# A change to a kernel

A Trainium2 kernel in raw Bass. Each change is traced through the code before it is run; then its result is given, and at the end why.

## The inputs

From the reference program:

~~~python
D_MODEL = 1024
BATCH = 1
SEQ = 512
DEPTH = 2
SC_WIDTH = D_MODEL // 2
SC_KERNEL = 3
MLA_HEADS = 8
MLA_NOPE = 64
MLA_ROPE = 32
MLA_V = 64
MLA_Q_RANK = 384
MLA_KV_RANK = 256
ROPE_BASE = 10000.0
Q_BLOCK = 128
IN_COLS = 3 * SC_WIDTH + MLA_Q_RANK + MLA_KV_RANK + MLA_ROPE
MIX_WIDTH = SC_WIDTH + MLA_HEADS * MLA_V
CONF_KERNEL = 31
CONF_WIDTH = D_MODEL
D_FF = 4 * D_MODEL
N_EVEN = (DEPTH + 1) // 2
N_ODD = DEPTH // 2
EPS = 1e-6
DEPTH_2 = 1
CHUNK = 64
N_META = 16
D_MIX = D_MODEL
D_ATTN = D_MIX // 2
HEAD_DIM = 64
N_HEADS = D_ATTN // HEAD_DIM
D_POOL = D_MIX - D_ATTN
POOL_WINDOWS = (2, 4, 8, 16)
N_POOL_GROUPS = len(POOL_WINDOWS)
POOL_GROUP_DIM = D_POOL // N_POOL_GROUPS
D_IN = 3 * D_ATTN + N_HEADS + D_POOL
D_FF_2 = ((8 * D_MODEL + 3 * 256 - 1) // (3 * 256)) * 256
_drawn_inputs = setup_inputs
def setup_inputs(seed=0):
    out = dict(first_inputs(seed))
    for name, value in second_inputs(seed + 1).items():
        if name != "x":
            out[name + "_2"] = value
    return out
def setup_inputs(seed=0):
    import zlib
    import numpy as np
    out = dict(_drawn_inputs(seed))
    spreads = {}
    factors = {'even_q_norm': 8.0,
     'even_kv_norm': 8.0,
     'odd_b_pw1': 4.906,
     'odd_b_dw': 2.672,
     'odd_ln_b': 5.287,
     'odd_b_pw2': 3.254,
     'meta_tokens_2': 3.384,
     'norm1_w_2': 3.858,
     'q_norm_w_2': 8.0,
     'k_norm_w_2': 8.0,
     'norm2_w_2': 3.206}
    for name, (base, spread) in spreads.items():
        noise = np.random.default_rng([zlib.crc32(name.encode()), seed]).standard_normal(out[name].shape)
        drawn = base * np.exp(spread * noise) if base else spread * noise
        out[name] = __import__('jax').numpy.asarray(drawn.astype(out[name].dtype))
    for name, factor in factors.items():
        out[name] = (out[name] * factor).astype(out[name].dtype)
    return out
~~~

## The kernel

This version passes the check below. Parts that the changes do not touch are left out, as marked.

~~~python
from contextlib import ExitStack
import numpy as np
import concourse.bass as bass
from concourse import mybir
F32 = mybir.dt.float32
F32R = mybir.dt.float32r
I32 = mybir.dt.int32
ALU = mybir.AluOpType
ACT = mybir.ActivationFunctionType
AX = mybir.AxisListType
P = 128
D = 1024
S = 512
KT = D // P
EPS = 1e-6
NEG = -1e30
RING = 4
SLOTS = 8
SCW = 512
# ... lines 20 to 26 stand in the diff
DVE_TAPS = 18
POOL_TAPS = TAPS - PE_TAPS - DVE_TAPS
FF = 4096
CHUNK = 16
NCHUNK = FF // P // CHUNK
META = 16
# ... lines 33 to 35 left out
DECAY_DMAS = HEADS * 2 * 2
# ... lines 37 to 52 left out
BLOCK0, TILE0 = {}, {}
NBLK = NTILE = 0
for _name, _b, _t in _PHASES:
    BLOCK0[_name], TILE0[_name] = NBLK, NTILE
    NBLK += _b
    NTILE += _t
_JOBS = [("x0", KT, D), ("q_lat", 3, QR), ("kv_lat", 2, KVR), ("meta", 1, D), ("m1", KT, D), ("x1", KT, D),
         ("m2", KT, D), ("x2", KT, D), ("ln", KT, D), ("m3", KT, D), ("x3", KT, D), ("m4", KT, D),
         ("x4", KT, D), ("x5", KT, D)]
JOB = {name: i for i, (name, _, _) in enumerate(_JOBS)}
SSQ_ADDS = [sum(t - (name[0] == "x") for name, t, _ in _JOBS[:i + 1]) for i in range(len(_JOBS))]
JOB_D = [d for _, _, d in _JOBS]
OPERANDS = ["x0", "x1", "x2", "ln", "x3", "x4", "x5"]
# ... lines 66 to 75 stand in the diff
for _i, _x in enumerate(PW1):
    PW1_TILE[_x] = _i
    PW1_BLOCK[_x] = _b
    _b += 1
# ... lines 80 to 86 stand in the diff
    with ctx:
        def sb(name, shape, dt=F32):
            return ctx.enter_context(nc.sbuf_tensor(name, shape, dt))
        def sem(name):
            return ctx.enter_context(nc.semaphore(name))
        KB = 1024
# ... lines 93 to 98 left out
        XH = sb("XH", [P, KT, S], F32R)
        XL = sb("XL", [P, KT, S], F32R)
        tmp = sb("tmp", [P, 2, S])
        sqb = sb("sqb", [P, 2, S])
# ... lines 103 to 122 left out
        A = nc.lookup_mloc(arena).addr
        MA = nc.lookup_mloc(m_area).addr
        QH = at("QH", A, 0, [P, HEADS, S], F32R)
        QL = at("QL", A, 16 * KB, [P, HEADS, S], F32R)
        KH = at("KH", A, 32 * KB, [P, HEADS, S], F32R)
        KL = at("KL", A, 48 * KB, [P, HEADS, S], F32R)
# ... lines 129 to 134 left out
        LH = at("LH", A, 64 * KB, [P, 5, S], F32R)
        LL = at("LL", A, 74 * KB, [P, 5, S], F32R)
        trig = at("trig", A, 84 * KB, [P, 2, S])
        y_conv = at("y_conv", MA, 0, [P, 4, S])
        rope_h = at("rope_h", MA, 8 * KB, [P, 2, S], F32R)
        rope_l = at("rope_l", MA, 12 * KB, [P, 2, S], F32R)
        prob = at("prob", MA, 0, [P, 4, S])
        PL = at("PL", MA, 8 * KB, [P, 2, 4, 2 * P], F32R)
        M = at("M", MA, 0, [P, KT, S])
        pos_i = at("pos_i", MA, 0, [P, S], I32)
        ang = at("ang", MA, 2 * KB, [P, S])
# ... lines 146 to 149 left out
        U = at("U", A, 0, [P, 2, UW])
# ... lines 151 to 163 left out
        P2H = at("P2H", A, 54 * KB, [P, 2, 5, 2 * P], F32R)
        P2L = at("P2L", A, 64 * KB, [P, 2, 5, 2 * P], F32R)
# ... lines 166 to 178 left out
        PS = ctx.enter_context(nc.psum_tensor("PS", [P, 8, S], F32))
        STAT, RB, HB, META_BANK = 4, 5, 6, 7
# ... lines 181 to 197 left out
        blocks_done = sem("blocks_done")
# ... lines 199 to 211 left out
        angles = sem("angles")
        trig_done = sem("trig_done")
# ... lines 214 to 222 stand in the diff
        inv_sum, p_done = sem("inv_sum"), sem("p_done")
        t_done, ph_done, pl_done, pv_done = sem("t_done"), sem("ph_done"), sem("pl_done"), sem("pv_done")
# ... lines 225 to 235 left out
        heads_done = sem("heads_done")
# ... lines 237 to 242 left out
        UNITS = HEADS * 4
# ... lines 244 to 258 left out
        def _(sp):
# ... lines 260 to 283 left out
            sp.wait_ge(rope_done, 1)
            for src, dst in ((rope_h, KH), (rope_l, KL)):
                by_parity = dst[:].bitcast(F32).rearrange("p (h two) s -> p two h s", two=2)
                for half in range(2):
                    for odd in range(2):
                        row = (0 if odd else NOPE) + half * HALF
                        sp.dma_start(by_parity[row:row + HALF, odd],
                                     src[0:HALF, half].bitcast(F32).unsqueeze(1).broadcast_to((HALF, HEADS // 2, S))
# ... lines 292 to 303 stand in the diff
                for r, cum in ((0, cum_h), (1, cum_l)):
                    for a in range(4):
# ... lines 306 to 315 left out
        def _(pool):
# ... lines 317 to 325 left out
            for half in range(2):
                rows = slice(half * HD, (half + 1) * HD)
                pool.wait_ge(consts, 6 + half)
                pool.memset(headones[rows, rows], 1.0).then_inc(consts, 1)
            def lo_range(a, b):
                def lo(n):
                    pool.wait_ge(w_hi, n + 1)
                    pool.tensor_tensor(wl[:, n % RING], raw[:, n % RING], wh[:, n % RING].bitcast(F32),
                                       ALU.subtract).then_inc(w_lo, 1)
                while a % RING:
                    lo(a)
                    a += 1
                if b // RING > a // RING:
                    with pool.Fori(a // RING, b // RING, 1) as g:
                        for j in range(RING):
                            pool.wait_ge(w_hi, g * RING + (j + 1))
                            pool.tensor_tensor(wl[:, j], raw[:, j], wh[:, j].bitcast(F32), ALU.subtract).then_inc(w_lo, 1)
                for n in range(max(a, b // RING * RING), b):
                    lo(n)
            def zero_rows(parts, blocks, before):
                pool.wait_ge(w_lo, blocks)
                for i, t in enumerate(parts):
                    pool.memset(t[:].bitcast(F32).rearrange("p (h two) s -> p two h s", two=2)[32:64, 1],
                                0.0).then_inc(rows_zero, 1)
                    pool.wait_ge(rows_zero, before + i + 1)
# ... lines 351 to 359 left out
            def add_squares(entry):
                before = SSQ_ADDS[JOB[entry]] - (KT - 1)
                for k in range(1, KT):
# ... lines 363 to 365 left out
                    pool.tensor_tensor(ssq[:], ssq[:], sqb[:, k % 2], ALU.add).then_inc(ssq_adds, 1)
            for n in range(3):
                pool.wait_ge(w_hi, n + 1)
                pool.tensor_tensor(wl[:, n], raw[:, n], wh[:, n].bitcast(F32), ALU.subtract).then_inc(w_lo, 1)
# ... lines 370 to 379 stand in the diff
            add_squares("x1")
            lo_range(BLOCK0["mlp0_up0"] + 4, n0 + 4)
            add_squares("x2")
            done = n0 + 4
            def lo_to(n):
                nonlocal done
                for i in range(done, n):
                    pool.wait_ge(w_hi, i + 1)
                    pool.tensor_tensor(wl[:, i % RING], raw[:, i % RING], wh[:, i % RING].bitcast(F32),
                                       ALU.subtract).then_inc(w_lo, 1)
                done = max(done, n)
# ... lines 391 to 397 left out
            def add_sum(j):
# ... lines 399 to 401 left out
                    pool.tensor_tensor(sum1[:], sum1[:], conv[:, j], ALU.add).then_inc(sum1_done, 1)
                else:
# ... lines 404 to 423 stand in the diff
            add_squares("x3")
            lo_range(BLOCK0["mlp1_up0"] + 4, BLOCK0["w_in_2"] + 4)
            add_squares("x4")
            lo_range(BLOCK0["w_in_2"] + 4, BLOCK0["w_out_2"] + 4)
            normalise(1)
            lo_range(BLOCK0["w_out_2"] + 4, BLOCK0["ffn_up"] + 4)
            add_squares("x5")
            lo_range(BLOCK0["ffn_up"] + 4, NBLK)
        NCONST = 8
        @block.scalar
        def _(sc):
            chain = [0]
            def step(ins):
                chain[0] += 1
                ins.then_inc(act, 1)
                sc.wait_ge(act, chain[0])
            def hi(n):
# ... lines 441 to 444 left out
                if n >= RING:
                    sc.wait_ge(blocks_done, n - RING + 1)
                sc.activation(wh[:, j], raw[:, j], ACT.Copy).then_inc(w_hi, 1)
            def hi_range(a, b):
# ... lines 449 to 452 left out
                if rounds > 1:
                    g0 = a // RING
                    with sc.Fori(g0, g0 + rounds, 1) as g:
                        for j in range(RING):
                            sc.wait_ge(raw_in[j], g * 16 + 16)
                            sc.wait_ge(blocks_done, g * RING + (j - RING + 1))
                            sc.activation(wh[:, j], raw[:, j], ACT.Copy).then_inc(w_hi, 1)
# ... lines 460 to 470 left out
            def keep_r2(entry):
                sc.wait_ge(rb_done, JOB[entry] + 1)
                sc.activation(r2[:], PS[:, RB], ACT.Copy).then_inc(r2_done, 1)
            def operand(entry):
                o = OPN[entry]
                for k in range(KT):
# ... lines 477 to 482 left out
                    sc.activation(XH[:, k], X[:, k], ACT.Copy, scale=ENTRY_GAIN[entry](k)).then_inc(xh, 1)
# ... lines 484 to 491 left out
                    sc.activation(sqb[:, k % 2], X[:, k], ACT.Square).then_inc(squares, 1)
# ... lines 493 to 501 left out
            sc.activation(ident_r[:], ident[:], ACT.Copy).then_inc(consts_r, 1)
            sc.activation(mask_r[:], hexp[:, 0], ACT.Copy).then_inc(consts_r, 1)
# ... lines 504 to 521 left out
            hi_range(15, BLOCK0["up_q"] + 4)
            ev = [0]
            def ev_copy(dst, src, **kw):
                ev[0] += 1
                sc.activation(dst, src, ACT.Copy, **kw).then_inc(ev_hi, 1)
            def heads_hi(dst, phase, t, done):
                b = (TILE0[phase] + t + (2 if phase == "up_q" else 0)) % 4
                sc.wait_ge(blocks_done, done)
                ev_copy(dst[0:NOPE, 2 * t], PS[0:NOPE, b])
                ev_copy(dst[NOPE:P, 2 * t + 1], PS[NOPE:P, b])
# ... lines 532 to 537 stand in the diff
            heads_hi(QH, "up_q", 2, nq + 3)
            heads_hi(QH, "up_q", 3, nq + 3)
            hi(nq + 6)
            for t in range(4):
                heads_hi(KH, "up_kn", t, BLOCK0["up_kn"] + 1)
            hi(nq + 7)
            for t in range(4):
# ... lines 545 to 552 stand in the diff
                for s in range(UNITS + 6):
                    if s < UNITS:
# ... lines 555 to 560 stand in the diff
                    u = s - 3
                    if 0 <= u < UNITS:
                        pair, q = u // 2, slice(P * (u % 2), P * (u % 2) + P)
                        if pair >= 2:
                            sc.wait_ge(pv_done, U0 // 2 + pair - 1)
# ... lines 566 to 573 stand in the diff
                            sc.activation(P2H[0:META, pair % 2, 4, q], small, ACT.Copy).then_inc(act, 1)
                            sc.activation(P2H[:, pair % 2, 0:i + 1, q], main, ACT.Copy).then_inc(ph_done, 1)
                            chain[0] += 1
# ... lines 577 to 584 stand in the diff
                                      ACT.Copy).then_inc(yh_done, 1)
            attention(0)
            nw = BLOCK0["w_out"]
            hi_range(nq + 9, nw + 8 + 4)
# ... lines 589 to 601 left out
            for i, (kind, j) in enumerate(PW1):
                if kind == "g":
                    sc.wait_ge(gate_z, j + 1)
                    sc.activation(sqb[:, 0], tmp[:, 1], ACT.Sigmoid, bias=col("b_pw1", KT + j)).then_inc(gate_s, 1)
                    sc.wait_ge(u_done, j + 1)
                    if j >= 2:
                        sc.wait_ge(blocks_done, n0 + PW1_BLOCK[("c", j - 2)] + 1)
                    sc.activation(UH[:, j % 2], U[:, j % 2], ACT.Copy).then_inc(uh_done, 1)
                    for t in range(POOL_TAPS):
                        if t == 0:
                            if j >= 2:
                                sc.wait_ge(conv_done, j - 1)
                            dst = acc_p[:, j % 2]
                        else:
                            if j:
                                sc.wait_ge(pool_taps, (j - 1) * (POOL_TAPS - 1) + t)
                            dst = tapped[:, t - 1]
# ... lines 619 to 625 stand in the diff
            for k in range(KT):
                sc.wait_ge(centred, k + 1)
                if k >= 2:
                    sc.wait_ge(ssq_adds, SSQ_ADDS[JOB["x2"]] + k - 1)
                sc.activation(sqb[:, k % 2], conv[:, k], ACT.Square).then_inc(squares, 1)
            root("ln")
            for k in range(KT):
# ... lines 633 to 635 left out
                sc.activation(sqb[:, k % 2], tmp[:, k % 2], ACT.Silu, bias=col("ln_b", k)).then_inc(ln_s, 1)
                sc.wait_ge(ln_s, k + 1)
                sc.activation(XH[:, k], sqb[:, k % 2], ACT.Copy).then_inc(xh, 1)
# ... lines 639 to 660 left out
            def pool_operand(t):
                sc.wait_ge(pooled_done, t + 1)
                sc.activation(pool_h[:, t], pooled[:, t], ACT.Copy).then_inc(pool_hi, 1)
# ... lines 664 to 674 left out
            sc.wait_ge(act, chain[0])
# ... lines 676 to 698 left out
            for t in range(4):
                sc.wait_ge(blocks_done, n0 + 18)
# ... lines 701 to 706 left out
            sc.wait_ge(blocks_done, BLOCK0["ffn_up"])
# ... lines 708 to 714 left out
            def silu(pair):
                sc.wait_ge(gate_z, pair + (KT + 1))
                sc.activation(sqb[:, 0], tmp[:, 0], ACT.Silu).then_inc(gate_s, 1)
# ... lines 718 to 720 left out
            with sc.Fori(1, HT2 // 2, 1) as g:
                for j in range(RING):
# ... lines 723 to 725 left out
                    sc.wait_ge(blocks_done, n - RING + 1)
                    sc.activation(wh[:, slot], raw[:, slot], ACT.Copy).then_inc(w_hi, 1)
# ... lines 728 to 731 left out
        def _(v):
            chain = [0]
            def step(ins):
                chain[0] += 1
                ins.then_inc(dve, 1)
                v.wait_ge(dve, chain[0])
            def sig(ins, s, n):
                ins.then_inc(s, 1)
                v.wait_ge(s, n)
            def tt(out, a, b, op):
                return v.tensor_tensor(out, a, b, op)
# ... lines 743 to 748 left out
            def f(ap):
                return ap.bitcast(F32)
# ... lines 751 to 763 left out
            def operand(entry):
                o, r = OPN[entry], R2N[entry]
                def update(k):
# ... lines 767 to 769 left out
                    tt(X[:, k], X[:, k], tmp[:, k % 2], ALU.add).then_inc(x_new, 1)
                def split(k):
                    v.wait_ge(xh, KT * o + k + 1)
                    stt(XL[:, k], X[:, k], ENTRY_GAIN[entry](k), f(XH[:, k]), ALU.mult, ALU.subtract).then_inc(xl, 1)
# ... lines 774 to 785 left out
            def scaled(dst, T, done, rows=P):
                v.wait_ge(blocks_done, done)
# ... lines 788 to 803 left out
            def square_latent(i):
                step(tt(sqb[:, 0], lat[:, i], lat[:, i], ALU.mult))
                add_squares(sqb[:, 0])
            def norm_latent(i, g):
                step(stt(lat[:, i], lat[:, i], g, PS[:, RB], ALU.mult, ALU.mult))
                step(v.tensor_copy(LH[:, i], lat[:, i]))
                sig(tt(LL[:, i], lat[:, i], f(LH[:, i]), ALU.subtract), lat_done, i + 1)
            def rotate(x1, x2, free1=None, free2=None):
                step(tt(sqb[:, 0], x1, trig[:, 0], ALU.mult))
                step(tt(sqb[:, 1], x2, trig[:, 1], ALU.mult))
                step(tt(sqb[:, 0], sqb[:, 0], sqb[:, 1], ALU.subtract))
                step(v.tensor_copy(rope_h[:, 0], sqb[:, 0]))
                step(tt(rope_l[:, 0], sqb[:, 0], f(rope_h[:, 0]), ALU.subtract))
                step(tt(sqb[:, 0], x2, trig[:, 0], ALU.mult))
                last = tt(sqb[:, 1], x1, trig[:, 1], ALU.mult)
                sig(last, bank_free, free1) if free1 else step(last)
                last = tt(sqb[:, 0], sqb[:, 0], sqb[:, 1], ALU.add)
                sig(last, bank_free, free2) if free2 else step(last)
                step(v.tensor_copy(rope_h[:, 1], sqb[:, 0]))
            clear_ssq("q_lat")
            for i in range(3):
                latent(i, True)
            latent(3, False)
            v.wait_ge(pos_in, 16)
# ... lines 828 to 833 left out
            scaled(tmp[:, 0], T0 + 5, n0 + 6)
# ... lines 835 to 840 left out
            scaled(tmp[:, 1], T0 + 6, n0 + 7)
            scaled(gate_c[:, 0], T0 + 7, n0 + 8)
            factor("kv_lat")
            scaled(gate_c[:, 1], T0 + 8, n0 + 9)
            v.wait_ge(rb_done, JOB["kv_lat"] + 1)
            for i in range(2):
                norm_latent(3 + i, col("kv_norm", i))
            v.wait_ge(trig_done, 1)
            rotate(tmp[:, 0], tmp[:, 1])
            sig(tt(rope_l[:, 1], sqb[:, 0], f(rope_h[:, 1]), ALU.subtract), rope_done, 1)
            v.wait_ge(meta_in, 16)
            step(tt(meta_n[:], meta[:], meta[:], ALU.mult))
            v.wait_ge(stat_done, JOB["meta"])
            ssq_n[0] += 1
            sig(v.tensor_reduce(ssq[:, 0:META], meta_n[:].rearrange("p k t -> p t k"), AX.X, ALU.add),
# ... lines 856 to 860 left out
            for i in range(4):
                scaled(sqb[:, 0], T0 + 11 + i, n0 + 12 + i)
                step(tt(gated[:, i, 1:S + 1], sqb[:, 0], gate_c[:, i], ALU.mult))
# ... lines 864 to 874 left out
            for i in range(4):
                scaled(sqb[:, 0], T0 + 15 + i, n0 + 16 + i)
                sig(tt(y_conv[:, i], y_conv[:, i], sqb[:, 0], ALU.mult), y_ready, i + 1)
            lo_n = [0]
            def ev_sub(dst, src, hi_part):
                lo_n[0] += 1
                v.wait_ge(ev_hi, lo_n[0])
                return tt(dst, src, f(hi_part), ALU.subtract)
            def heads_lo(H, L, phase, t):
                b = (TILE0[phase] + t + (2 if phase == "up_q" else 0)) % 4
                ev_sub(L[0:NOPE, 2 * t], PS[0:NOPE, b], H[0:NOPE, 2 * t]).then_inc(ev_lo, 1)
                ev_sub(L[NOPE:P, 2 * t + 1], PS[NOPE:P, b], H[NOPE:P, 2 * t + 1]).then_inc(bank_free, 1)
            T = TILE0["up_q"]
            v.wait_ge(blocks_done, BLOCK0["up_q"] + 1)
            v.wait_ge(kpe_in, 16 * K_ROPE_DMAS)
            rotate(PS[:, T % 4], PS[:, (T + 1) % 4], T + 1, T + 2)
            sig(tt(rope_l[:, 1], sqb[:, 0], f(rope_h[:, 1]), ALU.subtract), rope_done, 2)
            for t in range(4):
                heads_lo(QH, QL, "up_q", t)
            for t in range(4):
# ... lines 895 to 902 stand in the diff
                    if s < UNITS:
                        v.wait_ge(s_done, U0 + s + 1)
# ... lines 905 to 907 left out
                    if 0 <= u < UNITS:
# ... lines 909 to 911 left out
                    if 0 <= u < UNITS:
                        pair, q = u // 2, slice(P * (u % 2), P * (u % 2) + P)
                        v.wait_ge(ph_done, U0 + u + 1)
                        main, small = turned_area(layer, u)
                        if layer == 0:
# ... lines 917 to 931 stand in the diff
                        tt(XL[rows, y], PS[rows, result_bank(layer, h)], f(XH[rows, y]), ALU.subtract).then_inc(yl_done, 1)
            attention(0)
            def outputs(phase, job, bias=None):
                v.wait_ge(stat_done, JOB[job])
                for m in range(KT):
                    T = TILE0[phase] + m
                    v.wait_ge(blocks_done, BLOCK0[phase] + m + 1)
                    if bias:
                        sig(ts(M[:, m], PS[:, T % 4], bias(m), ALU.add), bank_free, T + 1)
# ... lines 941 to 950 left out
            def mlp(layer, entry, out_job):
                operand(entry)
                v.wait_ge(r2_done, R2N[entry] + 1)
                for c in range(NCHUNK):
# ... lines 955 to 958 left out
                    with v.Fori(0, CHUNK // 4, 1) as g:
                        for j in range(4):
                            T = g * 4 + (T0 + j)
                            own = g * 8 + (base + 2 * j)
                            v.wait_ge(blocks_done, g * 4 + (n0 + j + 1))
                            tt(tmp[:, 0], PS[:, (T0 + j) % 4], r2[:], ALU.mult).then_inc(bank_free, 1)
                            v.wait_ge(bank_free, T + 1)
                            stt(tmp[:, 1], tmp[:, 0], 0.0, tmp[:, 0], ALU.max, ALU.mult).then_inc(dve, 1)
                            v.wait_ge(dve, own + 1)
                            v.tensor_copy(HH[:, g * 4 + j], tmp[:, 1]).then_inc(dve, 1)
                            v.wait_ge(dve, own + 2)
                            tt(HL[:, g * 4 + j], tmp[:, 1], f(HH[:, g * 4 + j]), ALU.subtract).then_inc(hid, 1)
# ... lines 971 to 978 left out
                    with v.Fori(0, KT // 4, 1) as g:
                        for j in range(4):
                            m = g * 4 + j
                            v.wait_ge(blocks_done, g * 8 + (n0 + 2 * j + 2))
# ... lines 983 to 988 left out
                            if last:
                                tt(tmp[:, 0], M[:, m], M[:, m], ALU.mult).then_inc(dve, 1)
                                v.wait_ge(dve, g * 4 + (base + j + 1))
                                tt(ssq[:], ssq[:], tmp[:, 0], ALU.add).then_inc(ssq_adds, 1)
# ... lines 993 to 999 left out
            v.wait_ge(r2_done, R2N["x2"] + 1)
# ... lines 1001 to 1003 left out
            for kind, j in PW1:
# ... lines 1005 to 1008 left out
                elif kind == "g":
                    v.wait_ge(blocks_done, done)
                    tt(tmp[:, 1], PS[:, T % 4], r2[:], ALU.mult).then_inc(gate_z, 1)
# ... lines 1012 to 1016 left out
                    for t in range(PE_TAPS, PE_TAPS + DVE_TAPS):
                        a = acc[:, b, t % 2]
                        w, src = col("w_dw", j * TAPS + t), U[:, b, t:t + S]
                        if t < PE_TAPS + 2:
                            ins = ts(a, src, w, ALU.mult)
                        else:
                            v.wait_ge(dve, chain[0] - (1 if t > PE_TAPS + 2 else 0))
# ... lines 1024 to 1031 left out
                else:
                    v.wait_ge(blocks_done, done)
# ... lines 1034 to 1039 left out
            for k in range(KT + 1):
                if k < KT:
                    stt(conv[:, k], PS[:, HB], -1.0 / D, conv[:, k], ALU.mult, ALU.add).then_inc(centred, 1)
# ... lines 1043 to 1047 left out
            for k in range(KT + 1):
                if k < KT:
                    if k >= 2:
                        v.wait_ge(ln_s, k - 1)
                    stt(tmp[:, k % 2], conv[:, k], col("ln_g", k), PS[:, RB], ALU.mult, ALU.mult).then_inc(ln_z, 1)
                if k:
                    v.wait_ge(xh, KT * OPN["ln"] + k)
                    tt(XL[:, k - 1], sqb[:, (k - 1) % 2], f(XH[:, k - 1]), ALU.subtract).then_inc(xl, 1)
# ... lines 1056 to 1112 left out
            def pool_tile(i):
# ... lines 1114 to 1117 left out
                src, w = u2, 1
                for d in range(i + 1):
                    dst = pool_a[:, d % 2]
# ... lines 1121 to 1167 left out
            with v.Fori(0, HT2 // 2, 1) as g:
                for j in range(2):
# ... lines 1170 to 1182 left out
                    tt(HL[:, p], tmp[:, 1], f(HH[:, p]), ALU.subtract).then_inc(hid, 1)
# ... lines 1184 to 1186 left out
            for m in range(KT):
                v.wait_ge(blocks_done, n0 + 3 * m + 3)
                tt(X[:, m], X[:, m], PS[:, (T0 + m) % 4], ALU.add).then_inc(bank_free, 1)
        @block.tensor
        def _(pe):
# ... lines 1192 to 1197 left out
            def keep_busy(count, out):
                for _ in range(count):
                    pe.matmul(out, ident_r[:], ident_r[:].unsqueeze(1).broadcast_to((P, out.shape[-1] // P, P)),
                              start=True, stop=True)
# ... lines 1202 to 1228 left out
            def tile(n, T, hooks={}, meta_out=None):
# ... lines 1230 to 1240 left out
                ins.then_inc(blocks_done, 1)
            def enter(phase, operand, hook_job=None):
# ... lines 1243 to 1246 left out
                for k in range(KT):
                    pe.wait_ge(xh, x0 + k + 1)
                    pe.wait_ge(xl, x0 + k + 1)
                    for t in range(3):
                        ins = products(PS[:, (T0 + t) % 4], *weight(n0 + t, k), XH[:, k], XL[:, k], k == 0, k == KT - 1)
                        if k == KT - 1:
                            ins.then_inc(blocks_done, 1)
# ... lines 1254 to 1282 left out
            for b in range(3):
                open_block(n0 + b)
                up(n0 + b, 0, T0 + 2 * b, 0, 3)
                up(n0 + b, 3, T0 + 2 * b + 1, 0, 3).then_inc(blocks_done, 1)
# ... lines 1287 to 1290 left out
            ins.then_inc(blocks_done, 1)
# ... lines 1292 to 1299 left out
            ins.then_inc(blocks_done, 1)
            def attention(layer):
                U0, H0 = layer * UNITS, layer * HEADS
                def scores(u):
                    h, i = divmod(u, 4)
                    q = slice(i * P, (i + 1) * P)
                    out = score_area(layer, u)
                    ring = 3 if layer == 0 else 2
# ... lines 1308 to 1313 stand in the diff
                        return
                    rows = slice(64 * (h % 2), 64 * (h % 2) + 64)
                    pair, a, b = h // 2, 32 * (h % 4), h // 4
                    w = P * (i + 1) + META
                    qh, ql, kh, kl = (x[rows, pair] for x in (Q2H, Q2L, K2H, K2L))
# ... lines 1319 to 1324 left out
                def turn(u):
# ... lines 1326 to 1329 left out
                    main, small = turned_area(layer, u)
# ... lines 1331 to 1339 left out
                def values(pair):
                    h, half = divmod(pair, 2)
                    ring = 2 if layer == 0 else 1
                    if half == 0 and h >= ring:
                        pe.wait_ge(yl_done, H0 + h - ring + 1)
                    cols_v = slice(h // 2 * P, h // 2 * P + P)
                    o = PS[:, result_bank(layer, h), half * 2 * P:(half + 1) * 2 * P]
                    keep_busy(W_VALUES[layer], o)
                    pe.wait_ge(pl_done, U0 + 2 * pair + 2)
                    if layer == 0:
                        for k in range(4):
                            ins = products(o, VH[:, k, cols_v], VL[:, k, cols_v], PH[:, pair % 2, k],
                                           PL[:, pair % 2, k], k == 0, k == 3)
                    else:
                        ph, pl = P2H[:, pair % 2], P2L[:, pair % 2]
                        products(o, V2H[0:META, 4, cols_v], V2L[0:META, 4, cols_v], ph[0:META, 4], pl[0:META, 4],
                                 True, False)
                        last = 2 * half + 1
                        for k in range(last + 1):
                            q = slice(P if k == last else 0, 2 * P)
# ... lines 1360 to 1379 stand in the diff
            norm_out("m1")
            def mlp(layer, entry, out_job):
                for c in range(NCHUNK):
# ... lines 1383 to 1385 left out
                    with pe.Fori(1 if c == 0 else 0, CHUNK // 4, 1) as g:
                        for j in range(4):
# ... lines 1388 to 1392 left out
                            ins.then_inc(blocks_done, 1)
                    h0 = (layer * NCHUNK + c) * CHUNK
                    n0, T0 = BLOCK0[f"mlp{layer}_down{c}"], TILE0[f"mlp{layer}_down{c}"]
                    with pe.Fori(0, KT // 4, 1) as g:
                        for j in range(4):
                            pe.wait_ge(bank_free, g * 4 + (T0 + j - 3))
                            for b in range(2):
# ... lines 1400 to 1405 left out
                                ins.then_inc(blocks_done, 1)
# ... lines 1407 to 1410 left out
            for kind, j in PW1[4:]:
# ... lines 1412 to 1418 left out
                for t in range(PE_TAPS):
# ... lines 1420 to 1423 left out
                    if t % SLOTS == SLOTS - 1 or t == PE_TAPS - 1:
                        ins.then_inc(blocks_done, 1)
            keep_busy(W_MEAN, PS[:, META_BANK])
            pe.wait_ge(sum1_done, KT)
            pe.matmul(PS[:, HB], ones[:], sum1[:], start=True, stop=True).then_inc(mean_done, 1)
# ... lines 1429 to 1436 left out
            def head_stat(e):
# ... lines 1438 to 1441 left out
                else:
                    pe.wait_ge(hsd, e)
                    pe.wait_ge(heads_done, e)
# ... lines 1445 to 1472 left out
            ins.then_inc(blocks_done, 1)
# ... lines 1474 to 1477 left out
            for i in range(4):
# ... lines 1479 to 1482 left out
                for kk in range(2):
# ... lines 1484 to 1487 left out
                    for t in range(4):
                        q = slice(t * P, (t + 1) * P)
# ... lines 1490 to 1500 stand in the diff
            pe.wait_ge(yl_done, 2 * HEADS)
            for m in range(KT):
# ... lines 1503 to 1505 left out
            with pe.Fori(1, HT2 // 2, 1) as g:
                for j in range(4):
# ... lines 1508 to 1511 left out
                    ins.then_inc(blocks_done, 1)
            h0 = 2 * NCHUNK * CHUNK
            n0, T0 = BLOCK0["ffn_down"], TILE0["ffn_down"]
            with pe.Fori(0, KT // 4, 1) as g:
                for j in range(4):
                    pe.wait_ge(bank_free, g * 4 + (T0 + j - 3))
                    for b in range(3):
# ... lines 1519 to 1524 left out
                        ins.then_inc(blocks_done, 1)
# ... lines 1526 to 1538 left out
    for half in range(2):
# ... lines 1540 to 1558 left out
    for layer in range(2):
# ... lines 1560 to 1570 left out
    for kind, j in PW1:
# ... lines 1572 to 1582 left out
    n0 = BLOCK0["w_in_2"]
# ... lines 1584 to 1590 left out
    n0 = BLOCK0["w_in_2b"]
# ... lines 1592 to 1652 left out
~~~

## The check

Each version is built for the chip and then run in the instruction-level simulator with its race detector on. The run must end, and the outputs must be finite and agree with the reference within bounds. A version can fail by a data race, a semaphore race, a deadlock, NaN or inf, wrong values, a read of memory that it has not written, or a refusal by the build. The simulator fills memory that was never written with NaN and refuses most reads of bytes that still belong to an earlier tile.

## Change 1, to the kernel above

~~~diff
--- before.py
+++ after.py
@@ -20,7 +20,7 @@
 QR, KVR, ROPE, HEADS, NOPE, DV = 384, 256, 32, 8, 64, 64
 QK = NOPE + ROPE
 HALF = ROPE // 2
-K_ROPE_DMAS, Q_ROPE_DMAS = 2 * 2 * 2, 2 * 2 * HEADS
+K_ROPE_DMAS, Q_ROPE_DMAS = 2 * 2 * 2, 2 * 2
 TAPS = 31
 PAD = TAPS // 2
 PE_TAPS = 8
@@ -66,10 +66,10 @@
 OPN = {name: i for i, name in enumerate(OPERANDS)}
 ENTRIES = ["x0", "x1", "x2", "x3", "x4", "x5"]
 R2N = {name: i for i, name in enumerate(ENTRIES)}
-PW1 = [("a", 0), ("g", 0), ("a", 1), ("g", 1), ("c", 0)]
+PW1 = [("a", 0), ("g", 0), ("a", 1), ("g", 1)]
 for _j in range(2, KT):
-    PW1 += [("a", _j), ("g", _j), ("c", _j - 1)]
-PW1 += [("c", KT - 1)]
+    PW1 += [("a", _j), ("c", _j - 2), ("g", _j)]
+PW1 += [("c", KT - 2), ("c", KT - 1)]
 SQUARES = {name: KT * i for i, name in enumerate(OPERANDS)}
 PW1_BLOCK, PW1_TILE = {}, {}
 _b = 0
@@ -80,7 +80,7 @@
 W_IN_2A = [("q", i) for i in range(4)] + [("f", 0)] + [("u", i) for i in range(4)] + [("k", 0)]
 W_IN_2B = [("k", i) for i in range(1, 4)] + [("v", i) for i in range(4)]
 HEAD_TILE = [TILE0["w_in_2"] + i for i in (0, 1, 2, 3, 9)] + [TILE0["w_in_2b"] + i for i in range(3)]
-W_STAT, W_FACTOR, W_UPDATE, W_MEAN, W_CENTRE, W_VALUES = 10, 3, 16, 24, 48, (4, 4)
+W_STAT, W_FACTOR, W_UPDATE, W_MEAN, W_CENTRE, W_VALUES, W_START = 10, 3, 16, 24, 48, (1, 1), 14
 P_OUT_STEPS = 4
 def build(nc, x_t, meta_t, positions, vectors, weights, out_t):
     ctx = ExitStack()
@@ -214,9 +214,11 @@
         meta_split = sem("meta_split")
         lat_done = sem("lat_done")
         rope_done = sem("rope_done")
+        y_hi, y_lo = sem("y_hi"), sem("y_lo")
         y_ready = sem("y_ready")
         rows_zero = sem("rows_zero")
-        kpe_in, qpe_in = sem("kpe_in"), sem("qpe_in")
+        kpe_in = sem("kpe_in")
+        qpe_in = [sem(f"qpe_in{h}") for h in range(HEADS)]
         ev_hi = sem("ev_hi")
         ev_lo = sem("ev_lo")
         s_done, neg_max, exp_done = sem("s_done"), sem("neg_max"), sem("exp_done")
@@ -292,12 +294,12 @@
                                      ).then_inc(kpe_in, 16)
             load_range(16, BLOCK0["w_out"] + 4)
             sp.wait_ge(rope_done, 2)
-            for src, dst in ((rope_h, QH), (rope_l, QL)):
-                for half in range(2):
-                    for h in range(HEADS):
+            for h in range(HEADS):
+                for src, dst in ((rope_h, QH), (rope_l, QL)):
+                    for half in range(2):
                         row = (0 if h % 2 else NOPE) + half * HALF
                         sp.dma_start(dst[row:row + HALF, h].bitcast(F32),
-                                     src[h * HALF:(h + 1) * HALF, half].bitcast(F32)).then_inc(qpe_in, 16)
+                                     src[h * HALF:(h + 1) * HALF, half].bitcast(F32)).then_inc(qpe_in[h], 16)
             load_range(BLOCK0["w_out"] + 4, BLOCK0["w_in_2"] + 14)
             sp.wait_ge(cum_done, 1)
             for b in range(2):
@@ -370,10 +372,13 @@
             add_squares("x0")
             lo_range(3, 5)
             zero_rows((KH, KL), 5, 0)
-            lo_range(5, BLOCK0["up_q"] + 2)
+            lo_range(5, BLOCK0["w_out"])
             pool.wait_ge(y_ready, 4)
-            zero_rows((QH, QL), BLOCK0["up_q"] + 2, 2)
-            lo_range(BLOCK0["up_q"] + 2, BLOCK0["w_out"] + 4)
+            zero_rows((QH, QL), BLOCK0["w_out"], 2)
+            for t in range(4):
+                pool.wait_ge(y_hi, t + 1)
+                pool.tensor_tensor(XL[:, t], y_conv[:, t], XH[:, t].bitcast(F32), ALU.subtract).then_inc(y_lo, 1)
+            lo_range(BLOCK0["w_out"], BLOCK0["w_out"] + 4)
             normalise(0)
             n0 = BLOCK0["pw1"]
             lo_range(BLOCK0["w_out"] + 4, BLOCK0["mlp0_up0"] + 4)
@@ -404,20 +409,20 @@
                     pool.tensor_copy(sum1[:], conv[:, 0]).then_inc(sum1_done, 1)
             for j in range(KT):
                 n = n0 + PW1_BLOCK[("g", j)]
-                lo_to(n + 4)
+                lo_to(n + 5)
                 b = j % 2
                 pool.wait_ge(uh_done, j + 1)
                 if j >= 2:
                     pool.wait_ge(blocks_done, n0 + PW1_BLOCK[("c", j - 2)] + 1)
                 pool.tensor_tensor(UL[:, b], U[:, b], UH[:, b].bitcast(F32), ALU.subtract).then_inc(ul_done, 1)
                 add_taps(j, 1, 3)
-                lo_to(n + 5)
+                lo_to(n + 6)
                 add_taps(j, 3, POOL_TAPS)
                 pool.wait_ge(dve_taps, j + 1)
                 pool.wait_ge(pool_taps, (j + 1) * (POOL_TAPS - 1))
                 pool.tensor_tensor(acc_p[:, b], acc_p[:, b], acc[:, b, 1], ALU.add).then_inc(taps_done, 1)
                 if j:
-                    lo_to(n + 6)
+                    lo_to(min(n + 7, n0 + len(PW1)))
                     add_sum(j - 1)
             add_sum(KT - 1)
             lo_range(done, BLOCK0["mlp1_up0"] + 4)
@@ -532,6 +537,9 @@
             nq = BLOCK0["up_q"]
             sc.wait_ge(y_ready, 4)
             hi(nq + 4)
+            for t in range(4):
+                sc.wait_ge(blocks_done, nq)
+                sc.activation(XH[:, t], y_conv[:, t], ACT.Copy).then_inc(y_hi, 1)
             heads_hi(QH, "up_q", 0, nq + 2)
             heads_hi(QH, "up_q", 1, nq + 2)
             hi(nq + 5)
@@ -545,8 +553,6 @@
                 sc.wait_ge(blocks_done, BLOCK0["up_v"] + 1)
                 ev_copy(VH[:, t], PS[:, (TILE0["up_v"] + t) % 4])
             hi(nq + 8)
-            for t in range(4):
-                ev_copy(XH[:, t], y_conv[:, t])
             def attention(layer):
                 U0, H0 = layer * UNITS, layer * HEADS
                 bufs = 4 if layer == 0 else 3
@@ -555,6 +561,8 @@
                         sc.wait_ge(neg_max, U0 + s + 1)
                         if s >= bufs:
                             sc.wait_ge(t_done, U0 + s - bufs + 1)
+                        if layer == 0 and s == 0:
+                            sc.wait_ge(y_lo, 4)
                         p = prob[:, s % 4] if layer == 0 else prob2[:, s % 3, 0:128 * (s % 4 + 1) + META]
                         sc.activation(p, score_area(layer, s), ACT.Exp, bias=cols[:, s % 4, 0:1],
                                       accum_out=cols[:, s % 4, 1:2]).then_inc(exp_done, 1)
@@ -566,8 +574,6 @@
                         sc.wait_ge(t_done, U0 + u + 1)
                         main, small = turned_area(layer, u)
                         if layer == 0:
-                            if u == 0:
-                                sc.wait_ge(ev_lo, 12)
                             sc.activation(PH[:, pair % 2, :, q], main, ACT.Copy).then_inc(ph_done, 1)
                         else:
                             i = u % 4
@@ -577,8 +583,8 @@
                     if layer == 1 and s % P_OUT_STEPS == 1 and s // P_OUT_STEPS < 4:
                         t = s // P_OUT_STEPS
                         sc.activation(XH[:, 4 + t], p_out(t), ACT.Copy).then_inc(p_out_h, 1)
-                    if s >= 8 and s % 4 == 0:
-                        h = (s - 8) // 4
+                    if s >= 9 and s % 4 == 1:
+                        h = (s - 9) // 4
                         rows = slice(64 * (h % 2), 64 * (h % 2) + 64)
                         sc.wait_ge(pv_done, U0 // 2 + 2 * h + 2)
                         sc.activation(XH[rows, (4 if layer == 0 else 0) + h // 2], PS[rows, result_bank(layer, h)],
@@ -619,7 +625,7 @@
                         first = PE_TAPS + DVE_TAPS + t
                         sc.activation(dst, U[:, j % 2, first:first + S], ACT.Copy,
                                       scale=col("w_dw", j * TAPS + first)).then_inc(products_done, 1)
-                upto = n0 + i + 4
+                upto = n0 + i + (5 if kind == "g" else 4)
                 hi_range(done, max(done, upto))
                 done = max(done, upto)
             hi_range(done, BLOCK0["pw2"] + 4)
@@ -895,8 +901,6 @@
                 heads_lo(KH, KL, "up_kn", t)
             for t in range(4):
                 ev_sub(VL[:, t], PS[:, (TILE0["up_v"] + t) % 4], VH[:, t]).then_inc(bank_free, 1)
-            for t in range(4):
-                ev_sub(XL[:, t], y_conv[:, t], XH[:, t]).then_inc(ev_lo, 1)
             def attention(layer):
                 U0, H0 = layer * UNITS, layer * HEADS
                 for s in range(UNITS + 7):
@@ -917,15 +921,17 @@
                             tt(PL[:, pair % 2, :, q], main, f(PH[:, pair % 2, :, q]), ALU.subtract).then_inc(pl_done, 1)
                         else:
                             i = u % 4
-                            step(tt(P2L[0:META, pair % 2, 4, q], small, f(P2H[0:META, pair % 2, 4, q]), ALU.subtract))
+                            chain[0] += 1
+                            tt(P2L[0:META, pair % 2, 4, q], small, f(P2H[0:META, pair % 2, 4, q]),
+                               ALU.subtract).then_inc(dve, 1)
                             tt(P2L[:, pair % 2, 0:i + 1, q], main, f(P2H[:, pair % 2, 0:i + 1, q]),
                                ALU.subtract).then_inc(pl_done, 1)
                     if layer == 1 and s % P_OUT_STEPS == 2 and s // P_OUT_STEPS < 4:
                         t = s // P_OUT_STEPS
                         v.wait_ge(p_out_h, t + 1)
                         tt(XL[:, 4 + t], p_out(t), f(XH[:, 4 + t]), ALU.subtract).then_inc(p_out_l, 1)
-                    if s >= 9 and s % 4 == 1:
-                        h = (s - 9) // 4
+                    if s >= 10 and s % 4 == 2:
+                        h = (s - 10) // 4
                         rows = slice(64 * (h % 2), 64 * (h % 2) + 64)
                         y = (4 if layer == 0 else 0) + h // 2
                         v.wait_ge(yh_done, H0 + h + 1)
@@ -1308,6 +1314,8 @@
                     if u >= ring:
                         pe.wait_ge(exp_done, U0 + u - ring + 1)
                     if layer == 0:
+                        if i == 0:
+                            pe.wait_ge(qpe_in[h], 16 * Q_ROPE_DMAS)
                         rows = slice(0, NOPE + ROPE) if h % 2 == 0 else slice(0, P)
                         products(out, QH[rows, h, q], QL[rows, h, q], KH[rows, h], KL[rows, h],
                                  True, True).then_inc(s_done, 1)
@@ -1360,20 +1368,20 @@
                             ins = products(o[:, q], V2H[:, k, cols_v], V2L[:, k, cols_v], ph[:, k, q], pl[:, k, q],
                                            False, k == last)
                     ins.then_inc(pv_done, 1)
-                for s in range(UNITS + 5):
+                for s in range(UNITS + 6):
                     if s < UNITS:
                         scores(s)
-                    if s >= 6 and s % 2 == 0:
-                        values((s - 6) // 2)
+                    if s >= 7 and s % 2 == 1:
+                        values((s - 7) // 2)
                     if 0 <= s - 3 < UNITS:
                         turn(s - 3)
             pe.wait_ge(bank_free, TILE0["w_out"])
             pe.wait_ge(kpe_in, 16 * K_ROPE_DMAS)
-            pe.wait_ge(qpe_in, 16 * Q_ROPE_DMAS)
             pe.wait_ge(rows_zero, 4)
+            keep_busy(W_START, PS[:, HB])
             attention(0)
             n0, T0 = BLOCK0["w_out"], TILE0["w_out"]
-            pe.wait_ge(ev_lo, 12)
+            pe.wait_ge(y_lo, 4)
             pe.wait_ge(yl_done, HEADS)
             for m in range(KT):
                 tile(n0 + m, T0 + m)
@@ -1490,11 +1498,12 @@
                         products(PS[:, (T0 + 3 + t) % 4], XH[:, k, q], XL[:, k, q], *w, k == 0, k == KT - 1)
                     ins = products(PS[0:META, META_BANK], meta_h[:, k], meta_l[:, k], *w, k == 0, k == KT - 1)
                 ins.then_inc(blocks_done, 1)
+            pe.wait_ge(heads_done, 8)
+            keep_busy(W_START, PS[:, HB])
             pe.wait_ge(decay_in, 16 * DECAY_DMAS)
             pe.wait_ge(consts_r, 2)
             pe.wait_ge(bank_free, T0 + 7)
             pe.wait_ge(v_meta_free, 1)
-            pe.wait_ge(heads_done, 8)
             attention(1)
             n0, T0 = BLOCK0["w_out_2"], TILE0["w_out_2"]
             pe.wait_ge(p_out_l, 4)
~~~

### Trace

1. Hunks in order.
- Q_ROPE_DMAS falls from 32 to 4.
- PW1 order becomes a0 g0 a1 g1 a2 c0 g2 a3 c1 g3 …, ending c6 c7.
- W_VALUES is (1, 1), and W_START = 14 is new.
- y_hi and y_lo are new semaphores; qpe_in becomes a list of eight.
- SP: Q rope copies go head by head, each on qpe_in[h].
- Pool: zero_rows(QH, QL) moves later; Pool now makes XL[:, 0:4] from y_conv.
- Pool conv loop: the lo_to bounds rise by one, and the last is clamped.
- ScalarE: XH[:, 0:4] from y_conv moves earlier; exp 0 waits y_lo; the ev_lo 12 wait goes; yh copies move one step later; the upto bound is +5 for "g".
- VectorE: the XL from y_conv loop goes; P2L small loses its own-queue wait; the yl step moves one later.
- TensorE: per-head qpe_in wait, values one step later, the full qpe_in wait goes, keep_busy on HB is added, y_lo replaces ev_lo, and the heads_done wait moves.

2. New y path. ScalarE waits `blocks_done, nq`, so the blocks before up_q have been multiplied before XH[:, 0:4] is overwritten. Pool waits `y_hi, t + 1`, then writes XL. Pool reads y_conv and XH and writes XL, all SBUF, which is legal for GpSimd. Is y_conv still being read when prob overwrites MA bytes 0 to 8 KiB? The first exp has `sc.wait_ge(y_lo, 4)`, and ScalarE's own reads are covered because y_lo follows y_hi. Closed by that line.

3. Does Pool's longer run before y deadlock? ScalarE's single hi calls run from nq+4 to nq+8, and hi_range resumes at nq+9. The printed waits use up_q blocks up to a count of nq+3, then one block each for up_kn and up_v, so w_out appears to be nq+5. lo_range(5, w_out) then needs w_hi nq+5, which hi(nq+4) supplies before heads_hi. The following lo_range to w_out+4 needs w_hi nq+9, which hi(nq+8) supplies before the exp loop. No cycle shows.

4. Removed waits: `pe.wait_ge(qpe_in, 16 * Q_ROPE_DMAS)` held all of attention(0) until all 32 copies had landed. Now scores(u) waits `qpe_in[h], 64` when i == 0. QH and QL for head h are covered: four copies of 16 each.

5. Did the old wait also protect the source? The copies read rope_h and rope_l. `rope_h = at("rope_h", MA, 8 * KB, [P, 2, S], F32R)` is MA bytes 8 to 12 KiB; rope_l is 12 to 16 KiB. `PL = at("PL", MA, 8 * KB, [P, 2, 4, 2 * P], F32R)` takes 2·4·256·4 = 8 KiB, so it is 8 to 16 KiB on the same 128 partitions. PL slot 0 is exactly rope_h, and slot 1 is rope_l.

6. First PL write. In TensorE's loop, s = 0..3 runs scores(0..3), all with h = 0, so only qpe_in[0] has been waited. At s = 3 turn(0) follows. ScalarE waits `t_done, U0 + 1` and writes PH; VectorE waits `ph_done, U0 + 1` and writes `PL[:, 0, :, 0:128]` on all partitions. Head 1's copy reads rope_h[16:32, 0] and [16:32, 1], and head 7's reads rope_h[112:128]. PL slot 0 with k = 0 and columns 0..127 lies on the first 512 bytes of rope_h[:, 0].

7. Could another line order these copies before that write? A wait on qpe_in in unprinted code would index the old single semaphore; all uses would have to change with it, and the diff has only TensorE's. Hence no printed or hidden VectorE or ScalarE line can wait for qpe_in[1..7]. SP's later weight loads are issued after the copies, but ScalarE waits for those only in `hi_range(nq + 9, ...)`, after attention(0), and head 0's copies are issued before head 1's, so even qpe_in[0] says nothing about head 1. The copies of heads 1 to 7 and the PL write are unordered: a data race on MA.

8. The remaining places. The conv loops: POOL_TAPS = 31-8-18 = 5. Pool at j = 0 has n = n0+1: lo_to(n+5) needs w_hi n0+6, given by ScalarE at i = 1 at the latest. After add_taps(0, 1, 3), which by its bounds counts two taps, lo_to(n+6) needs w_hi n0+7. ScalarE at i = 2 ("a") has upto n0+6; i = 3 (g1) has upto n0+8, and that after its tap loop.

9. In that loop with j = 1, t = 3 waits `pool_taps` 3. Pool has given 2 and then waits for w_hi n0+7. Does a hidden earlier fill help? The starting `done` is not printed, but Pool's own starts at n0+4, matching i = 0's upto of n0+4. On that reading it is a circular wait. For j = 1, lo_to(n+6) needs n0+9, and i = 5 (c0) gives n0+9 before g2, so only the first pair fails. This lies in pw1, after attention(0).

10. P2L small: VectorE signals pl_done on the second instruction only. TensorE reads the small part after pl_done; the queue is strict FIFO per the skill's PSUM page, though whether that alone orders both writes for the detector is left open. It comes later still.

11. values at s = 7, 9, …, 37 gives pairs 0..15, and range(38) holds them. yh at s = 9, 13, …, 37 gives heads 0..7, and yl at 10..38 fits UNITS + 7 = 39. Counts agree.

12. Ranking: the PL write over rope sources still under DMA is met in layer 0's attention, on every schedule lacking an edge. The conv cycle comes afterwards in the run. The forecast is a data race first, with the deadlock the alternative if the detector lets the copies go.

Verdict before the run: it fails with a data race (chance of passing: 4 in 100).

### Result

The version failed with a data race.

~~~text
RaceCondition: Single-core race (core 0)
WRITE(PL_66) without proper synchronization with prior op READ(rope_h_63) that updates qpe_in2 to 16, but this WRITE only waited on qpe_in2 >= 0. The prior op is SDMA packets on HWDGE queue of SP (qSPDynamicHW) engines 0,1,2,3,4,5,6,7,8,9,10,11,12,13,14,15 (#55 on engine 0).
Prior Instruction I-228 :  SP DMACopy out=[dt.float32@QH_49_set+263168:[[4096, 16], [1, 512]]] in=[dt.float32@rope_h_63_set+32768:[[1024, 16], [1, 512]]] queue=qSPDynamicHW mode=Copy oob_is_err=True cce_op=AluOpType.bypass single_packet=False ant_dge_precooked=False  update:S[qpe_in2]+=16
Current Instruction I-2924 : DVE TensorTensor wait:S[ph_done]>=1 out=[dt.float32r@PL_66_set:[[2048, 128], [256, 4], [1, 128]]] in=[dt.float32@PS_set+1024:[[4096, 128], [1, 512]], dt.float32@PH_55_set:[[2048, 128], [256, 4], [1, 128]]] op=AluOpType.subtract  update:S[pl_done]++1
~~~

## Trying a fix

Steps 5 to 7 found it: I-2924, the first PL write, has ph_done 1 but qpe_in2 0, while head 2's copy I-228 reads rope_h. VectorE must wait for 64 on all eight semaphores. Step 9's likely cycle needs Pool's second fill at j = 0 deferred.

~~~diff
--- before.py
+++ after.py
@@ -417,5 +417,5 @@
                 pool.tensor_tensor(UL[:, b], U[:, b], UH[:, b].bitcast(F32), ALU.subtract).then_inc(ul_done, 1)
                 add_taps(j, 1, 3)
-                lo_to(n + 6)
+                lo_to(n + (6 if j else 5))
                 add_taps(j, 3, POOL_TAPS)
                 pool.wait_ge(dve_taps, j + 1)
@@ -919,4 +919,7 @@
                         main, small = turned_area(layer, u)
                         if layer == 0:
+                            if u == 0:
+                                for landed in qpe_in:
+                                    v.wait_ge(landed, 16 * Q_ROPE_DMAS)
                             tt(PL[:, pair % 2, :, q], main, f(PH[:, pair % 2, :, q]), ALU.subtract).then_inc(pl_done, 1)
                         else:
~~~

Each semaphore gets exactly four copies of 16, so the waits order every rope_h and rope_l read before PL, and SP's copies need nothing from that VectorE write. TensorE keeps its per-head waits. At j = 0 Pool now finishes its four taps before asking for n0 + 8, which ScalarE supplies after g1 at the latest. The risk is a left-out wait in the reordered conv phase, or a detector objection to the P2L small write. Chance of passing: 83 in 100.

The patched version passed the check.

The pass confirms that waiting for all eight `qpe_in` semaphores before the first PL write removes the race; the patched version was not run on a chip. It gives up overlap of later heads' copies with that write and what follows. "VectorE must wait" is too strong: a source outside PL would do. The `j` = 0 edit guesses at ScalarE's left-out starting `done` and was not tested alone, so its need is unproven.

## Why change 1 failed

The rule is that a write needs an ordering edge after an earlier read of the same bytes, a DMA's read of its source included. Before the change, the deleted full wait held TensorE, and so everything after the scores. A chip could be harmed: a late copy would take PL data into QH or QL. The Trainium skill's DMA page gives completion semaphores as the ordering.

The trace in hindsight. Steps 5 to 7 decided it, with the real cause. Step 9's "a circular wait", which the step itself makes conditional, and its "only the first pair fails" are not proven: they lean on an unprinted starting `done` in ScalarE's left-out lines, and no version with the change's own Pool fills is shown to reach them. Step 12's "deadlock the alternative" is as weak. The pass of the patched version does not settle either, since it also changed the fill at `j` = 0.

Step 7's "heads 1 to 7" is likely one head too wide: VectorE waits `s_done, U0 + s + 1` before the first PL write. If the left-out offset is u = s - 4, it had seen score 4, hence qpe_in[1]. The pass also settles steps 2, 3, 10 and 11 for the simulator.

To carry over. When one wait for all copies is split into a wait per destination, check whether the old wait also protected the copies' source from being overwritten by a buffer that shares any of its bytes.
